# A change to a kernel

A Trainium2 kernel in Tile for eight cores. Each change is traced through the code before it is run; then its result is given, and at the end why.

## The inputs

From the reference program:

~~~python
D_MODEL = 2048
BATCH = 1
SEQ = 512
DEPTH = 1
N_META = 16
CHUNK = 128
PAD = CHUNK - N_META
A_HEADS = 8
A_DK = 64
A_DV = 2 * A_DK
Q_W = A_HEADS * 2 * A_DK
V_W = A_HEADS * A_DV
D_SSM = D_MODEL
S_HEADDIM = 64
S_HEADS = D_SSM // S_HEADDIM
S_GROUPS = 4
S_HPG = S_HEADS // S_GROUPS
S_STATE = 128
S_CONV = 4
CONV_DIM = D_SSM + 2 * S_GROUPS * S_STATE
SPLIT_SIZES = [Q_W, Q_W, V_W, V_W, D_SSM, CONV_DIM, S_HEADS, D_MODEL, D_MODEL]
P_IN = sum(SPLIT_SIZES)
SPLIT_IDX = [int(v) for v in np.cumsum(SPLIT_SIZES)[:-1]]
EPS = 1e-6
NEG = -1e30
kernel_name = 'hybrid_diffattn_ssd_gated_merge'
_first_inputs = setup_float32
_narrow_inputs = setup_float32
~~~

The reference program's inputs, by name, type and shape, before any split over the cores:

~~~text
x: bfloat16 [1, 512, 2048]
meta: bfloat16 [16, 2048]
norm_g: bfloat16 [1, 2048]
w_in: bfloat16 [1, 2048, 13344]
conv_w: bfloat16 [1, 4, 3072]
conv_b: bfloat16 [1, 3072]
dt_bias: bfloat16 [1, 32]
a_log: bfloat16 [1, 32]
d_skip: bfloat16 [1, 32]
ssm_norm_g: bfloat16 [1, 2048]
lam_q1: bfloat16 [1, 64]
lam_k1: bfloat16 [1, 64]
lam_q2: bfloat16 [1, 64]
lam_k2: bfloat16 [1, 64]
subln_g: bfloat16 [1, 128]
w_br_attn: bfloat16 [1, 1024, 2048]
w_br_ssm: bfloat16 [1, 2048, 2048]
w_out: bfloat16 [1, 2048, 2048]
final_g: bfloat16 [2048]
~~~

## The kernel

This version passes the check below. Parts that the changes do not touch are left out, as marked.

~~~python
import math
import ml_dtypes
import numpy as np
import concourse.bass as bass
import concourse.tile as tile
from concourse import mybir
F32 = mybir.dt.float32
BF = mybir.dt.bfloat16
ACT = mybir.ActivationFunctionType
ALU = mybir.AluOpType
AX = mybir.AxisListType
D = 2048
KT = 16
NT = 4
M = 16
S = 512
L = S + M
EPS = 1e-6
GROUP = [list(range(8))]
CORES = ("core_a", "core_b", "hbm")
O_Q, O_K, O_V, O_G, O_Z = 0, 1024, 2048, 3072, 4096
O_XS, O_B, O_C, O_DT = 6144, 8192, 8704, 9216
O_MA, O_MS = 9248, 11296
def input_shard_spec():
    return {
        "x": (None, CORES, None),
        "w_br_attn": (None, None, CORES),
        "w_br_ssm": (None, None, CORES),
        "w_out": (None, None, CORES),
        "final_g": (CORES,),
        "ssm_norm_g": (None, CORES),
        "dt_bias": (None, CORES),
        "a_log": (None, CORES),
        "d_skip": (None, CORES),
    }
def _tables():
# ... lines 37 to 39 left out
    tri_gt = (i[:, None] > i[None, :]).astype(np.float32)
    neg = np.where(i[None, :] > i[:, None], np.float32(-1e30), np.float32(0))
    ones = np.ones((128, 128), np.float32)
    mm = np.zeros((128, 128), np.float32)
    mm[:M] = 1.0
    consts = np.concatenate([ident, tri_le, tri_gt, neg, ones, mm], axis=1).astype(ml_dtypes.bfloat16)
    j = np.arange(L)
    alibi = np.zeros((8, 2, L), np.float32)
# ... lines 48 to 52 left out
def kernel(tc, ins, outs):
    nc = tc.nc
    V, A, G, T, SY = nc.vector, nc.scalar, nc.gpsimd, nc.tensor, nc.sync
# ... lines 56 to 64 left out
    with ExitStack() as es:
        cp = es.enter_context(tc.tile_pool(name="cp", bufs=1))
        wp = es.enter_context(tc.tile_pool(name="wp", bufs=2))
        pp = es.enter_context(tc.tile_pool(name="pp", bufs=2, space=bass.MemoryType.PSUM))
        pt = es.enter_context(tc.tile_pool(name="pt", bufs=2, space=bass.MemoryType.PSUM))
        ps = es.enter_context(tc.tile_pool(name="ps", bufs=2, space=bass.MemoryType.PSUM))
        pm = es.enter_context(tc.tile_pool(name="pm", bufs=1, space=bass.MemoryType.PSUM))
        py_ = es.enter_context(tc.tile_pool(name="py", bufs=1, space=bass.MemoryType.PSUM))
        grpv = nc.vector.partition_id() // 2
        wz = cp.tile([128, 128], BF, name="wz")
        G.memset(wz[:], 0.0)
        kT = [cp.tile([128, L], BF, name=f"kT{m}") for m in range(2)]
        for m in range(2):
            G.memset(kT[m][64 * (1 - m):64 * (1 - m) + 64, :], 0.0)
        uC = cp.tile([128, KT, S], BF, name="uC", tag="uC")
        scr = cp.tile([128, KT * 512], BF, name="scr", tag="w_m")
        xs_ = scr[:, 0:D]
        xa2a = scr[:, D:2 * D].rearrange("p (r c) -> p r c", r=8)
        xm_ = cp.tile([128, D], BF, name="xm", tag="w_ba")
        xm = xm_[0:M, :]
        identt = cp.tile([128, 128], BF, name="identt")
        ident = identt[:]
        con = cp.tile([128, 640], BF, name="con")
        tri_le, tri_gt = con[:, 0:128], con[:, 128:256]
        neg, ones, mmask = con[:, 256:384], con[:, 384:512], con[:, 512:513]
        rows = cp.tile([19, 128], BF, name="rows")
        rcv = cp.tile([5, 384], BF, name="rcv")
        cw, cb_ = ins["conv_w"], ins["conv_b"]
        xo = pid * 256
        bco = grp * 128 + par * 512
        def wsrc(off, n, k0=0, k1=KT):
            return w_in[0, k0 * 128:k1 * 128, bass.ds(off, n)].rearrange("(k p) c -> p k c", p=128)
        def wload(t_, off, n, k0=0, k1=KT):
            SY.dma_start(out=t_[:, k0:k1, :], in_=wsrc(off, n, k0, k1))
        w_xs = cp.tile([128, KT, 256], BF, name="w_xs", tag="w_xs")
        w_bc = cp.tile([128, KT, 128], BF, name="w_bc")
        w_vd = cp.tile([128, KT, 132], BF, name="w_vd")
        w_kqz = cp.tile([128, 8448], BF, name="w_kqz")
# ... lines 103 to 105 left out
        w_g = cp.tile([128, KT, 128], BF, name="w_g")
        w_m = cp.tile([128, KT, 512], BF, name="w_m", tag="w_m")
        dtb = cp.tile([128, 4], BF, name="dtb")
        alog = cp.tile([128, 4], BF, name="alog")
        dsk = cp.tile([128, 2], BF, name="dsk")
        lamv = cp.tile([128, 4, 64], BF, name="lamv")
        fg = cp.tile([128, 256], BF, name="fg")
        A.dma_start(out=rows[0:16, :], in_=ins["norm_g"][0, :].rearrange("(k c) -> k c", c=128))
        SY.dma_start(out=xs_[0:64, :], in_=x[0, :, :])
        SY.dma_start(out=ident, in_=consts_d[:, 0:128])
        for k in range(0, 8, 4):
            wload(w_xs, xo + O_XS, 256, k, k + 4)
        A.dma_start(out=xs_[64:128, :], in_=x[0, :, :])
        A.dma_start(out=xm, in_=ins["meta"][:, :])
        xgate = []
        for k in range(8, 16, 4):
# ... lines 122 to 125 left out
        SY.dma_start(out=rcv[4:5, 256:384], in_=cb_[0:1, bass.ds(bco + 2048, 128)])
        wload(w_bc, bco + O_B, 128, 0, 8)
        wload(w_bc, bco + O_B, 128, 8, 16)
        xgate.append(SY.dma_start(out=con[:], in_=consts_d[:, 128:768]))
        for m in range(2):
            o = 64 * (1 - m)
# ... lines 132 to 146 left out
        def gdma(out, in_):
            gated.append(SY.dma_start(out=out, in_=in_))
# ... lines 149 to 151 left out
            gdma(out=w_m[:, i:i + 8, 0:256], in_=wsrc(pid * 256 + O_MA, 256, i, i + 8))
            gdma(out=w_m[:, i:i + 8, 256:512], in_=wsrc(pid * 256 + O_MS, 256, i, i + 8))
        wmg = gated[2:]
        w_o = cp.tile([128, 16, 256], BF, name="w_o")
        gdma(out=w_o[:], in_=ins["w_out"][0].rearrange("(k p) c -> p k c", p=128))
        gdma(out=fg[:], in_=ins["final_g"][:].unsqueeze(0).to_broadcast([128, 256]))
        xres = cp.tile([128, NT, 256], BF, name="xres")
        w_ba = cp.tile([128, 8, 256], BF, name="w_ba", tag="w_ba")
        gdma(out=w_ba[:], in_=ins["w_br_attn"][0].rearrange("(k p) c -> p k c", p=128))
        w_bs = cp.tile([128, 16, 256], BF, name="w_bs", tag="w_xs")
        gdma(out=w_bs[:], in_=ins["w_br_ssm"][0].rearrange("(k p) c -> p k c", p=128))
        ssq = cp.tile([128, 5, 2], F32, name="ssq")
        G.memset(ssq[:], 0.0)
        epst = cp.tile([128, 1], F32, name="epst")
        G.memset(epst[:], EPS)
        nhalf = cp.tile([128, 5], F32, name="nhalf")
        G.memset(nhalf[:], -0.5)
        qT = [cp.tile([128, S], BF, name=f"qT{m}") for m in range(2)]
        raw = [cp.tile([128, 3 + L], BF, name=f"raw{i}") for i in range(3)]
        xdt = [cp.tile([128, 4, 128], BF, name=f"xdt{c}") for c in range(NT)]
        prb = [cp.tile([128, 4, 128], BF, name=f"prb{c}") for c in range(NT)]
        yg_all = [cp.tile([128, 8, 258], BF, name=f"yga{t}") for t in range(NT)]
        yg_mine = cp.tile([128, NT, 258], BF, name="yg_mine")
        oa_all = [cp.tile([128, 8, 128], BF, name=f"oaa{t}") for t in range(NT)]
        oa_mine = cp.tile([128, NT, 128], BF, name="oa_mine")
        bc_all = cp.tile([128, 8, L], BF, name="bc_all")
        bct = cp.tile([128, 2, L], BF, name="bct")
        mg_mine = cp.tile([128, NT, 2, 128], BF, name="mg_mine")
        f_all = [yg_all[t][:, :, 0:257] for t in range(NT)]
        f_mine = cp.tile([128, NT, 257], BF, name="f_mine")
        with tc.manual_schedule(engines={mybir.EngineType.PE, mybir.EngineType.Pool, mybir.EngineType.DVE, mybir.EngineType.Activation}):
            uT = cp.tile([128, KT * L], BF, name="uT", tag="uT")
            um = uT[:, 0:KT * M]
            uX = uT[:, KT * M:].rearrange("p (g r k f) -> p g r k f", g=4, r=8, k=4)
            def ux(k):
                return uX[:, k // 4, :, k % 4, :]
            def ucopy(g_):
                V.tensor_copy(uC[:, 4 * g_:4 * g_ + 4, :].rearrange("p k (r f) -> p r k f", r=8), uX[:, g_])
            def umk(k):
                return um[:, k * M:(k + 1) * M]
            mg_all = [uX[:, t].rearrange("p r (c h) f -> p r c (h f)", c=2) for t in range(NT)]
            u_mine = cp.tile([128, KT, 64], BF, name="u_mine", tag="junkv")
            sq_mine = cp.tile([128, 2], F32, name="sq_mine")
            sq_all = cp.tile([128, 8, 2], F32, name="sq_all")
            cc = es.enter_context(tc.collective(replica_groups=GROUP, shared_outs=[uT[:], sq_all[:], xa2a, bc_all[:], *[y[:] for y in yg_all], *[o[:] for o in oa_all]], sems=9 + 4 * NT))
            SB, SYG, SOA, SMG, SF, SX = 0, 1, 1 + NT, 1 + 2 * NT, 2 + 3 * NT, 3 + 4 * NT
            cols = cp.tile([128, 20], F32, name="cols")
            gcol = cols[:, 0:16]
            rstd = cp.tile([128, 5], F32, name="rstd")
            ms = cp.tile([128, 5], F32, name="ms")
            def ssa(acc, xa, P_):
                ja = cp.tile([128, D // 2], BF, name="ja", tag="junk")
                A.activation(ja[0:P_], xa, ACT.Square, scale=D ** -0.5, accum_out=acc)
            rhl = cp.tile([128, 2, 5], BF, name="rhl")
            dg = cp.tile([128, 2, 5, 128], BF, name="dg", tag="tl")
            def hilo(a, b, eng):
                n = b - a
                eng.tensor_copy(rhl[:, 0, a:b], rstd[:, a:b])
                eng.tensor_tensor(rhl[:, 1, a:b], rstd[:, a:b], rhl[:, 0, a:b], ALU.subtract)
                for h_ in range(2):
                    eng.tensor_tensor(dg[:, h_, a:b, :], ident.unsqueeze(1).to_broadcast([128, n, 128]), rhl[:, h_, a:b].unsqueeze(2).to_broadcast([128, n, 128]), ALU.mult)
            pw_ = pp.tile([128, S], F32, name="pw_", tag="pp")
            for _ in range(14):
                T.matmul(pw_[:, 0:128], lhsT=wz[:], rhs=wz[:], start=True, stop=True)
            pr = pm.tile([128, 64], BF, name="pr", tag="pm")
            T.transpose(pr[:, 0:16], rows[0:16, :], ident[0:16, 0:16])
            V.tensor_copy(cols[:, 0:16], pr[:, 0:16])
            for g_ in range(4):
                pool, tag = ((pt, "pt"), (ps, "ps"))[g_ % 2]
                tp = pool.tile([128, 4, 64], BF, name="tp", tag=tag)
                for k in range(4):
                    T.transpose(tp[:, k, :], xs_[0:64, (4 * g_ + k) * 128:(4 * g_ + k + 1) * 128], ident[0:64, 0:64])
                sl = slice(4 * g_, 4 * g_ + 4)
                xe = V.tensor_tensor(u_mine[:, sl, :], tp[:], gcol[:, sl].unsqueeze(2).to_broadcast([128, 4, 64]), ALU.mult)
                for d_ in (xgate[0:1], (), xgate[1:], ())[g_]:
                    tc.add_manual_dep(d_.ins, xe.ins.name, mybir.DependencyInfo(mybir.DependencyClass.Sync, mybir.DependencyReason.DATA), reason="after the first pieces of x")
                iu = cc.remote_dma_broadcast_einops(uX[:, g_], u_mine[:, sl, :], remote_sem=cc.sems[SX + g_], repeat="R p k f -> S p R k f")
                cc.wait_inc(cc.sems[SX + g_], iu, acquire=[uX[:, g_]])
            for i in range(3):
                G.memset(raw[i][:, 0:3], 0.0)
            for m in range(2):
                o = 64 * (1 - m)
                G.memset(qT[m][o:o + 64, :], 0.0)
                G.memset(qT[m][o:o + 32, :], 1.0)
            for c in range(NT):
                G.memset(xdt[c][:], 0.0)
                G.memset(prb[c][:], 0.0)
            A.activation(wp.tile([128, 1], F32, name="warm")[:], epst[:], ACT.Tanh)
            ssa(sq_mine[:, 0:1], xs_[:, 0:1024], 128)
            V.scalar_tensor_tensor(uC[:, 14:16, :].rearrange("p k f -> p (k f)"), xs_[:, 1024:], 1.0 / D, xs_[:, 1024:], ALU.mult, ALU.mult, accum_out=sq_mine[:, 1:2])
            iq = cc.remote_dma_broadcast_einops(sq_all[:], sq_mine[:], remote_sem=cc.sems[SX + 4], repeat="R p f -> S p R f")
            cc.wait_inc(cc.sems[SX + 4], iq, acquire=[sq_all[:]])
            for g_ in range(4):
                ucopy(g_)
            def mmfull(p, w, c0):
                for k in range(KT):
                    T.matmul(p[:], lhsT=w[:, k, c0:c0 + 128], rhs=ux(k), start=k == 0, stop=k == KT - 1)
            def mmmeta(p2, w, c0):
                for k in range(KT):
                    T.matmul(p2[:, 0:M], lhsT=w[:, k, c0:c0 + 128], rhs=umk(k), start=k == 0, stop=k == KT - 1)
            pxs = [pp.tile([128, S], F32, name="p", tag="pp") for _ in range(2)]
            for g_ in range(4):
                for i in range(2):
                    for k in range(4 * g_, 4 * g_ + 4):
                        T.matmul(pxs[i][:], lhsT=w_xs[:, k, i * 128:i * 128 + 128], rhs=ux(k), start=k == 0, stop=k == KT - 1)
            tpm = pt.tile([128, 16, M], BF, name="tpm", tag="pt")
            for k in range(KT):
                T.transpose(tpm[:, k, :], xm[:, k * 128:(k + 1) * 128], ident[0:M, 0:M])
            ssa(ssq[0:M, 4, 0:1], xm[:, 0:1024], M)
            ssa(ssq[0:M, 4, 1:2], xm[:, 1024:], M)
            V.tensor_tensor(um.rearrange("p (k f) -> p k f", f=M), tpm[:], gcol.unsqueeze(2).to_broadcast([128, 16, M]), ALU.mult)
            for h_ in range(2):
                sl = slice(64 * h_, 64 * h_ + 64)
                sqv = sq_all[sl].rearrange("p (t h) f -> p t h f", h=2)
                V.scalar_tensor_tensor(ms[sl, 0:4], sqv[:, :, h_, 0], EPS, sqv[:, :, h_, 1], ALU.add, ALU.add)
            V.tensor_scalar(ms[:, 4:5], ssq[:, 4, 0:1], ssq[:, 4, 1:2], EPS, ALU.add, ALU.add)
            G.tensor_tensor(rstd[:], ms[:], nhalf[:, 0:5], ALU.pow)
            G.tensor_tensor(rstd[:, 4:5], rstd[:, 4:5], mmask, ALU.mult)
            hilo(0, 4, V)
            hilo(4, 5, V)
            rsh = cp.tile([128, 5], F32, name="rsh")
            V.tensor_scalar_mul(rsh[:], rstd[:], 0.5)
            prc = pm.tile([128, 64], BF, name="prc", tag="pm")
            for i in range(3):
                T.transpose(prc[:, 6 * i:6 * i + 5], rcv[:, i * 128:(i + 1) * 128], ident[0:5, 0:5])
            hcv = cp.tile([128, 18], F32, name="hcv")
            V.tensor_scalar_mul(hcv[:].rearrange("p (i j) -> p i j", j=6)[:, :, 0:5], prc[:, 0:18].rearrange("p (i j) -> p i j", j=6)[:, :, 0:5], 0.5)
            def cwc(i, j):
                return hcv[:, 6 * i + j:6 * i + j + 1]
            xsT = [cp.tile([128, L], BF, name=f"xsT{i}") for i in range(2)]
            bc_mine = cp.tile([128, L], BF, name="bc_mine")
            pbc = ps.tile([128, 512], F32, name="pbc", tag="ps")
            pb = py_.tile([128, 512], F32, name="pb", tag="py")
            for k in range(KT):
                T.matmul(pbc[:], lhsT=w_bc[:, k, :], rhs=ux(k), start=k == 0, stop=k == KT - 1)
                if k == 11:
                    for h_ in range(2):
                        T.matmul(pb[:], lhsT=ones, rhs=dg[:, h_, 0:4, :], start=h_ == 0, stop=h_ == 1)
            pbc2 = pm.tile([128, 512], F32, name="pbc2", tag="pm")
            mmmeta(pbc2, w_bc, 0)
            for i in range(2):
                mmmeta(pbc2[:, 32 + 32 * i:64 + 32 * i], w_xs, i * 128)
            for h_ in range(2):
                T.matmul(pbc2[:, 128:128 + M], lhsT=ones, rhs=dg[:, h_, 4, 0:M], start=h_ == 0, stop=h_ == 1)
            rb_ = cp.tile([128, S], F32, name="rb_")
            rb = rb_[:]
            rbm = cp.tile([128, M], F32, name="rbm")
            if True:
                A.copy(rb, pb[:])
                accs, ths = {}, {}
                def raw_meta(i, p2):
                    V.tensor_tensor(raw[i][:, 3:3 + M], p2[:, 0:M], rbm[:], ALU.mult)
                def raw_main(i, p):
                    V.tensor_tensor(raw[i][:, 3 + M:], p, rb, ALU.mult)
                def tap(i, j):
                    acc = accs[i]
                    V.scalar_tensor_tensor(acc[:], raw[i][:, j:j + L], cwc(i, j), acc[:], ALU.mult, ALU.add)
                def tap3(i):
                    accs[i] = wp.tile([128, L], F32, name="acc", tag="acc")
                    A.activation(accs[i][:], raw[i][:, 3:], ACT.Identity, bias=cwc(i, 4), scale=cwc(i, 3))
                def ctanh(i):
                    ths[i] = wp.tile([128, L], BF, name="th", tag="th")
                    A.activation(ths[i][:], accs[i][:], ACT.Tanh)
                def cend(i, dst):
                    return V.scalar_tensor_tensor(dst[:], ths[i][:], 1.0, accs[i][:], ALU.add, ALU.mult)
                pq = ps.tile([128, S], F32, name="pq", tag="ps")
                mmfull(pq, w_q, 0)
                def qevac(m):
                    sl = slice(64 * m, 64 * m + 64)
                    V.scalar_tensor_tensor(qT[m][sl, :], pq[sl, :], 0.125, rb[sl, :], ALU.mult, ALU.mult)
                taps = cp.tile([128, 2, L], F32, name="taps", tag="junk")
                tapz = cp.tile([128, L], F32, name="tapz", tag="junkv")
                tapb = [taps[:, 0, :], taps[:, 1, :], tapz[:]]
                def tapa(j):
                    A.activation(tapb[j], raw[0][:, j:j + L], ACT.Copy, scale=cwc(0, j))
                def tapp(j):
                    G.tensor_tensor(accs[0][:], accs[0][:], tapb[j], ALU.add)
                raw_main(0, pxs[0][:])
                V.tensor_copy(rbm[:], pbc2[:, 128:128 + M])
                raw_meta(2, pbc2)
                raw_main(2, pbc[:])
                for i in range(2):
                    raw_meta(i, pbc2[:, 32 + 32 * i:64 + 32 * i])
                mmmeta(pbc2[:, 96:128], w_k, 0)
                tap3(2)
                tap(2, 2)
                tap(2, 1)
                tap(2, 0)
                tap3(0)
                tapa(0)
                ia = cc.remote_dma_broadcast_einops(xa2a, xs_.rearrange("p (r c) -> p r c", r=8), remote_sem=cc.sems[SX + 5], rearrange="R p S c -> S p R c")
                cc.wait_inc(cc.sems[SX + 5], ia, acquire=[xa2a])
                tapp(0)
                tapa(1)
                tapp(1)
                ctanh(2)
                raw_main(1, pxs[1][:])
                tap3(1)
                tapa(2)
                bci = cend(2, bc_mine)
                for g_ in gated:
                    tc.add_manual_dep(g_.ins, bci.ins.name, mybir.DependencyInfo(mybir.DependencyClass.Sync, mybir.DependencyReason.DATA), reason="after bc")
                ib = cc.remote_dma_broadcast_einops(bc_all[:], bc_mine[:], remote_sem=cc.sems[SB], repeat="R p f -> S p R f")
                cc.wait_inc(cc.sems[SB], ib, acquire=[bc_all[:]])
                tapp(2)
                xrc = [G.tensor_copy(xres[64 * h_:64 * h_ + 64], xa2a[64 * h_:64 * h_ + 64].rearrange("p (t h) c -> p t h c", h=2)[:, :, h_, :]) for h_ in range(2)]
                for g_ in wmg:
                    tc.add_manual_dep(g_.ins, xrc[1].ins.name, mybir.DependencyInfo(mybir.DependencyClass.Sync, mybir.DependencyReason.DATA), reason="after the residual")
                ctanh(0)
                tap(1, 2)
                for m in range(2):
                    sl = slice(64 * m, 64 * m + 64)
                    V.tensor_tensor(kT[m][sl, 0:M], pbc2[sl, 96:96 + M], rbm[sl, :], ALU.mult)
                qevac(0)
                qevac(1)
                ea = cp.tile([128, 4], F32, name="ea")
                A.activation(ea[:], alog[:], ACT.Exp)
                mmf = cp.tile([128, 1], F32, name="mmf")
                V.tensor_copy(mmf[:], mmask)
                v = cp.tile([128, 5, 128], BF, name="v")
                dtr = cp.tile([128, 5, 4], F32, name="dtr")
                def vdt(b):
                    pool, tag = ((py_, "py"), (pm, "pm"), (ps, "ps"), (pp, "pp"), (py_, "py"))[b]
                    p = pool.tile([128, 512], F32, name="p", tag=tag)
                    for k in range(KT):
                        T.matmul(p[:, 0:132], lhsT=uC[:, k, (b - 1) * 128:b * 128] if b else uT[:, k * M:k * M + 128], rhs=w_vd[:, k, :], start=k == 0, stop=k == KT - 1)
                    rc = 4 if b == 0 else b - 1
                    A.activation(v[:, b, :], p[:, 0:128], ACT.Copy, scale=rstd[:, rc:rc + 1])
                    V.scalar_tensor_tensor(dtr[:, b, :], p[:, 128:132], rstd[:, rc:rc + 1], dtb[:], ALU.mult, ALU.add)
                sa = cp.tile([128, 5, 4], F32, name="sa")
                dt = cp.tile([128, 5, 4], F32, name="dt")
                dab = cp.tile([128, 5, 4], BF, name="dab")
                dst_ = cp.tile([128, 5, 4], F32, name="dst_")
                dec = cp.tile([128, 5, 4], F32, name="dec")
                dtd = cp.tile([128, 5, 4], F32, name="dtd")
                tl = cp.tile([128, NT, 4, 128], BF, name="tl", tag="tl")
                def softplus():
                    A.activation(sa[:], dtr[:], ACT.Abs)
                    A.activation(sa[:], sa[:], ACT.Exp, scale=-1.0)
                    A.activation(sa[:], sa[:], ACT.Ln, bias=1.0)
                def softplus2():
                    V.scalar_tensor_tensor(dt[:], dtr[:], 0.0, sa[:], ALU.max, ALU.add)
                    V.tensor_scalar(dt[:, 0, :], dt[:, 0, :], mmf[:], None, ALU.mult)
                    V.scalar_tensor_tensor(dab[:], dt[:], -1.0, ea[:].unsqueeze(1).to_broadcast([128, 5, 4]), ALU.mult, ALU.mult)
                def TL(c):
                    G.tensor_tensor(tl[:, c], tri_le.unsqueeze(1).to_broadcast([128, 4, 128]),
                                    dab[:, c + 1, :].unsqueeze(2).to_broadcast([128, 4, 128]), ALU.mult)
                def decays():
                    pd = pm.tile([128, 512], F32, name="pd", tag="pm")
                    T.matmul(pd[:, 0:20], lhsT=tri_gt, rhs=dab[:], start=True, stop=True)
                    T.matmul(pd[:, 32:52], lhsT=ones, rhs=dab[:], start=True, stop=True)
                    A.activation(dst_[:], pd[:, 0:20], ACT.Exp)
                    A.activation(dec[:], pd[:, 32:52], ACT.Exp)
                    V.tensor_mul(dtd[:], dt[:], dst_[:])
                prl = pt.tile([128, 64], BF, name="prl", tag="pt")
                T.transpose(prl[:, 0:19], rows[:, :], ident[0:19, 0:19])
                V.tensor_copy(cols[:, 16:19], prl[:, 16:19])
                shalf = cp.tile([128, 2], F32, name="shalf")
                V.tensor_scalar_mul(shalf[:], cols[:, 16:18], 0.5)
                sub4 = cp.tile([128, 1], F32, name="sub4")
                V.tensor_scalar_mul(sub4[:], cols[:, 18:19], 0.4)
                vdt(0)
                tap(1, 1)
                vdt(1)
                tap(1, 0)
                cend(0, xsT[0])
                vdt(2)
                ctanh(1)
                vdt(3)
                cend(1, xsT[1])
                vdt(4)
                softplus()
                pk = ps.tile([128, S], F32, name="pk", tag="ps")
                mmfull(pk, w_k, 0)
                dskf = cp.tile([128, 2], F32, name="dskf")
                V.tensor_copy(dskf[:], dsk[:])
                lp = cp.tile([128, 2, 64], F32, name="lp")
                V.tensor_mul(lp[:], lamv[:, 0:2, :], lamv[:, 2:4, :])
                ld = cp.tile([128, 2], F32, name="ld")
# ... lines 431 to 433 left out
                def kevac(m):
                    sl = slice(64 * m, 64 * m + 64)
                    V.tensor_tensor(kT[m][sl, M:], pk[sl, :], rb[sl, :], ALU.mult)
                nlam = cp.tile([128, 1], F32, name="nlam")
                g_sil = cp.tile([128, S], BF, name="g_sil")
                zy = cp.tile([128, 2, S], BF, name="zy", tag="junkv")
                gm = cp.tile([128, NT, 512], BF, name="gm", tag="junk")
                def silu_evac(p, dst):
                    h_ = wp.tile([128, L], F32, name="zh", tag="acc")
                    V.tensor_tensor(h_[:, 0:S], p[:], rb, ALU.mult)
                    th_ = wp.tile([128, L], BF, name="zt", tag="th")
                    A.activation(th_[:, 0:S], h_[:, 0:S], ACT.Tanh, scale=0.5)
                    pend.append(lambda: V.scalar_tensor_tensor(dst, th_[:, 0:S], 1.0, h_[:, 0:S], ALU.add, ALU.mult))
                def fillers():
                    for w, c0, dst in ((w_g, 0, g_sil[:]), (w_z, 0, zy[:, 0, :]), (w_z, 128, zy[:, 1, :])):
                        p = pp.tile([128, S], F32, name="p", tag="pp")
                        for k in range(KT):
                            T.matmul(p[:], lhsT=w[:, k, c0:c0 + 128], rhs=ux(k), start=k == 0, stop=k == KT - 1)
                            if k == KT - 1:
                                silu_evac(p, dst)
                            yield
                    for t in range(NT):
                        p = pp.tile([128, S], F32, name="p", tag="pp")
                        for k in range(KT):
                            T.matmul(p[:], lhsT=uC[:, k, t * 128:(t + 1) * 128], rhs=w_m[:, k, :], start=k == 0, stop=k == KT - 1)
                            if k == KT - 1:
                                A.activation(gm[:, t, :], p[:], ACT.Tanh, scale=rsh[:, t:t + 1])
                            yield
                fgen = fillers()
                fcount = [0]
                pend = []
                def flush():
                    while pend:
                        pend.pop(0)()
                def F(n):
                    flush()
                    for _ in range(n):
                        if next(fgen, 0) == 0:
                            return
                        fcount[0] += 1
                oss = cp.tile([128, NT], F32, name="oss")
                aT = w_kqz[:, 0:2560].rearrange("p (b s) -> p b s", b=5)
                wbcf = w_bc[:].rearrange("p k c -> p (k c)")
                At = [w_kqz[:, 2560:3200], w_kqz[:, 3200:3840], wbcf[:, 0:640], wbcf[:, 640:1280]]
                def BCT():
                    V.tensor_copy(bct[:], bc_all[:, bass.ds(grpv * 2, 2), :])
                bT, cT = bct[:, 0, :], bct[:, 1, :]
                def chunk_off(c):
                    return 0 if c == 0 else M + (c - 1) * 128
                stp = {}
                def tp(c):
                    o = chunk_off(c)
                    tpx = pt.tile([128, 3, 128], BF, name="tpx", tag="pt")
                    T.transpose(tpx[:, 0, :], xsT[0][:, o:o + 128], ident)
                    T.transpose(tpx[:, 1, :], xsT[1][:, o:o + 128], ident)
                    T.transpose(tpx[:, 2, :], bT[:, o:o + 128], ident)
                    xk = tpx[:, 0:2, :].rearrange("p t (h e) -> p (t h) e", h=2)
                    if c < 4:
                        btok = wp.tile([128, 128], BF, name="btok")
                        A.copy(btok[:], tpx[:, 2, :])
                        xdec = wp.tile([128, 4, 64], BF, name="xdec")
                        V.tensor_tensor(xdec[:], xk, dtd[:, c, :].unsqueeze(2).to_broadcast([128, 4, 64]), ALU.mult)
                        stp[c] = (btok, xdec)
                    if c > 0:
                        for hh in range(2):
                            V.tensor_tensor(xdt[c - 1][:, hh::2, hh * 64:hh * 64 + 64], tpx[:, 0:2, hh * 64:hh * 64 + 64],
                                            dt[:, c, hh::2].unsqueeze(2).to_broadcast([128, 2, 64]), ALU.mult)
                st_prev = [None]
                stt = {}
                def pst(c):
                    btok, xdec = stp[c]
                    pst = pm.tile([128, 512], F32, name="pst", tag="pm")
                    T.matmul(pst[:, 0:256], lhsT=btok[:], rhs=xdec[:], start=True, stop=True)
                    st = cp.tile([128, 4, 64], F32, name="st", tag="st")
                    pv_ = pst[:, 0:256].rearrange("p (h e) -> p h e", h=4)
                    if c == 0:
                        V.tensor_copy(st[:], pv_)
                    else:
                        V.tensor_tensor(st[:], stt[c - 1][:], pv_, ALU.add)
                    if c < NT - 1:
                        stt[c] = cp.tile([128, 4, 64], F32, name="stt", tag="stt")
# ... lines 515 to 518 left out
                def C(c):
                    o = chunk_off(c)
                    py = py_.tile([128, 512], F32, name="py", tag="py")
                    T.matmul(py[:, 256:384], lhsT=bT[:, o:o + 128], rhs=cT[:, o:o + 128], start=True, stop=True)
                    lce = wp.tile([128, 2, 4, 128], BF, name="lce")
                    for j in range(2):
                        pg = ps.tile([128, 4, 128], F32, name="pg", tag="ps")
                        T.matmul(pg[:], lhsT=(tri_gt, ones)[j], rhs=tl[:, c - 1], start=True, stop=True)
                        A.activation(lce[:, j], pg[:], ACT.Exp)
                    cst[c] = (py, lce)
                def Cb(c):
                    o = chunk_off(c)
                    py, lce = cst[c]
                    cbm = wp.tile([128, 128], BF, name="cbm")
                    V.tensor_tensor(cbm[:], py[:, 256:384], tri_le, ALU.mult)
                    V.tensor_tensor(lce[:, 0], lce[:, 0], cbm[:].unsqueeze(1).to_broadcast([128, 4, 128]), ALU.mult)
                    V.tensor_tensor(lce[:, 1], lce[:, 1], cT[:, o:o + 128].unsqueeze(1).to_broadcast([128, 4, 128]), ALU.mult)
                def Y(c):
# ... lines 537 to 548 left out
                    yg = wp.tile([128, 2, 128], BF, name="yg")
# ... lines 550 to 552 left out
                    sq = wp.tile([128, 2, 128], BF, name="sq")
                    A.activation(sq[:], yg[:], ACT.Square, scale=0.5)
                    cst[c] = (sq, yg)
                def Pq(c):
                    t = c - 1
                    sq, yg = cst[c]
                    for j in range(2):
                        A.activation(yg_mine[:, t, j * 128:(j + 1) * 128], yg[:, j, :], ACT.Copy, scale=shalf[:, j:j + 1])
                    pss = pt.tile([128, 2], F32, name="pss", tag="pt")
                    for j in range(2):
                        T.matmul(pss[:, 0:1], lhsT=sq[:, j, :], rhs=ones[:, 0:1], start=j == 0, stop=j == 1)
                    V.tensor_copy(yg_mine[:, t, 256:257], pss[:, 0:1])
                    V.tensor_tensor(yg_mine[:, t, 257:258], pss[:, 0:1], yg_mine[:, t, 256:257], ALU.subtract)
                    i1 = cc.remote_dma_broadcast_einops(yg_all[t][:], yg_mine[:, t], remote_sem=cc.sems[SYG + t], repeat="R p f -> S p R f")
                    cc.wait_inc(cc.sems[SYG + t], i1, acquire=[yg_all[t][:]])
                oss = cp.tile([128, NT], F32, name="oss")
                om = cp.tile([128, NT], F32, name="om")
                orr = cp.tile([128, NT], F32, name="orr")
                rr = cp.tile([128, NT, 2], F32, name="rr")
                osb_ = {}
                sst = {}
                def Sc(i):
                    w = min(M + 128 * (i + 1), 512)
                    Sp = [ps.tile([128, 512], F32, name="Sp", tag="ps") for _ in range(2)]
# ... lines 577 to 579 left out
                    if last:
                        Sx = pm.tile([128, 512], F32, name="Sx", tag="pm")
# ... lines 582 to 587 left out
                    nm = wp.tile([128, 2], F32, name="nm")
                    for m in range(2):
                        V.tensor_reduce(nm[:, m:m + 1], Sp[m][:, 0:w], axis=AX.X, op=ALU.max, negate=True)
                    if last:
                        nm2 = wp.tile([128, 2], F32, name="nm2")
                        V.tensor_reduce(nm2[:], Sx[:, 0:2 * M].rearrange("p (m c) -> p m c", m=2), axis=AX.X, op=ALU.max, negate=True)
                        V.tensor_tensor(nm[:], nm[:], nm2[:], ALU.min)
                    P = wp.tile([128, 2, L], BF, name="P")
                    sm2 = None
                    sm = wp.tile([128, 2], F32, name="sm")
                    for m in range(2):
                        A.activation(P[:, m, 0:w], Sp[m][:, 0:w], ACT.Exp, bias=nm[:, m:m + 1], accum_out=sm[:, m:m + 1])
                    if last:
                        sm2 = wp.tile([128, 2], F32, name="sm2")
# ... lines 602 to 604 left out
                def Sb(i):
                    P, sm, sm2 = sst[i]
                    if sm2 is not None:
                        V.tensor_add(sm[:], sm[:], sm2[:])
                    V.reciprocal(rr[:, i], sm[:])
                    rat = wp.tile([128, 1], F32, name="rat")
                    V.scalar_tensor_tensor(rat[:], rr[:, i, 1:2], nlam[:], sm[:, 0:1], ALU.mult, ALU.mult)
                    wf = M + 128 * (i + 1)
                    V.scalar_tensor_tensor(At[i][:, 0:wf], P[:, 1, 0:wf], rat[:], P[:, 0, 0:wf], ALU.mult, ALU.add)
                def Tr(i):
                    qs = slice(128 * i, 128 * i + 128)
                    tpa = pt.tile([128, 5, 128], BF, name="tpa", tag="pt")
                    T.transpose(tpa[:, 0, :], At[i][:, 0:128], ident)
                    for b in range(1, i + 2):
                        T.transpose(tpa[:, b, :], At[i][:, M + 128 * (b - 1):M + 128 * b], ident)
                    A.copy(aT[:, 0:i + 2, qs], tpa[:, 0:i + 2, :])
                def O(i):
                    qs = slice(128 * i, 128 * i + 128)
                    po = pm.tile([128, 512], F32, name="po", tag="pm")
                    T.matmul(po[:, 0:128], lhsT=aT[:, 0, qs], rhs=v[:, 0, :], start=True, stop=False)
                    for b in range(1, i + 2):
                        T.matmul(po[:, 0:128], lhsT=aT[:, b, qs], rhs=v[:, b, :], start=False, stop=b == i + 1)
                    osb = wp.tile([128, 128], F32, name="osb")
                    A.activation(osb[:], po[:, 0:128], ACT.Copy, scale=rr[:, i, 0:1])
                    oj = wp.tile([128, 128], F32, name="oj")
                    A.activation(oj[:], osb[:], ACT.Square, accum_out=oss[:, i:i + 1])
                    osb_[i] = osb
                def Ob(i):
                    V.tensor_scalar(om[:, i:i + 1], oss[:, i:i + 1], 1.0 / 128, EPS, ALU.mult, ALU.add)
                    G.tensor_tensor(orr[:, i:i + 1], om[:, i:i + 1], nhalf[:, 0:1], ALU.pow)
                def Oc(i):
                    on = wp.tile([128, 128], BF, name="on")
                    V.tensor_scalar(on[:], osb_[i][:], orr[:, i:i + 1], None, ALU.mult)
                    osb_[i] = on
                def N(i):
                    tpo = pt.tile([128, 128], BF, name="tpo", tag="pt")
                    T.transpose(tpo[:], osb_[i][:], ident)
                    V.scalar_tensor_tensor(oa_mine[:, i], tpo[:], sub4[:], g_sil[:, i * 128:(i + 1) * 128], ALU.mult, ALU.mult)
                    i2 = cc.remote_dma_broadcast_einops(oa_all[i][:], oa_mine[:, i], remote_sem=cc.sems[SOA + i], repeat="R p f -> S p R f")
                    cc.wait_inc(cc.sems[SOA + i], i2, acquire=[oa_all[i][:]])
                rgp = cp.tile([128, 4, 4], F32, name="rgp")
                def RG(t):
                    rg = wp.tile([128, 4], F32, name="rg")
                    V.tensor_reduce(rg[:], yg_all[t][:, :, 256:258].rearrange("p (g r) f -> p g r f", r=2), axis=AX.XY, op=ALU.add)
                    V.tensor_scalar(rg[:], rg[:], 1.0 / 512, EPS, ALU.mult, ALU.add)
                    G.tensor_tensor(rgp[:, t], rg[:], nhalf[:, 0:4], ALU.pow)
                fss = cp.tile([128, NT + 1], F32, name="fss")
                mbs = {}
                def branch(t, mid=None, dmid=None):
                    ts_ = slice(t * 128, (t + 1) * 128)
                    acc = wp.tile([128, 256], F32, name="sacc", tag="sacc")
                    for gp in range(2):
                        py = ps.tile([128, 2, 256], F32, name="pys", tag="ps")
# ... lines 658 to 673 left out
                    pa = (py_ if t else pm).tile([128, S], F32, name="pa", tag="py" if t else "pm")
                    for h in range(8):
                        T.matmul(pa[:, 0:256], lhsT=oa_all[t][:, h, :], rhs=w_ba[:, h, :], start=h == 0, stop=h == 7)
                    mb = wp.tile([128, 2, 256], BF, name="mb")
# ... lines 678 to 680 left out
                def mgsend(t):
                    tpm2 = pt.tile([128, 2, 128], F32, name="tpm2", tag="pt")
# ... lines 683 to 685 left out
                    if t < NT - 1:
                        A.activation(mg_mine[:, t], tpm2[:], ACT.Copy, scale=0.5)
                        i3 = cc.remote_dma_broadcast_einops(mg_all[t], mg_mine[:, t], remote_sem=cc.sems[SMG + t], repeat="R p c f -> S p R c f")
                        cc.wait_inc(cc.sems[SMG + t], i3, acquire=[mg_all[t]])
                    else:
                        for c in range(2):
                            A.activation(mg_mine[:, t, c], tpm2[:, c, :], ACT.Copy, scale=0.5)
                            i3 = cc.remote_dma_broadcast_einops(mg_all[t][:, :, c], mg_mine[:, t, c], remote_sem=cc.sems[SMG + t + c], repeat="R p f -> S p R f")
                            cc.wait_inc(cc.sems[SMG + t + c], i3, acquire=[mg_all[t][:, :, c]])
                def outproj(t, mid=None, at=9):
                    p = (pm, pp)[t % 2].tile([128, S], F32, name="p", tag=("pm", "pp")[t % 2])
# ... lines 697 to 701 left out
                    hj = wp.tile([128, 256], BF, name="hj", tag="ma")
# ... lines 703 to 705 left out
                    i4 = cc.remote_dma_broadcast_einops(f_all[t], f_mine[:, t], remote_sem=cc.sems[SF + t], repeat="R p f -> S p R f")
                    cc.wait_inc(cc.sems[SF + t], i4, acquire=[f_all[t]])
                def outproj_last(mid):
                    t = NT - 1
                    hj = wp.tile([128, 256], BF, name="hj", tag="ma")
                    for h_, (a_, b_) in enumerate(((0, 128), (128, 256))):
                        p = (pp, ps)[h_].tile([128, S], F32, name="p", tag=("pp", "ps")[h_])
# ... lines 713 to 723 left out
                        i4 = cc.remote_dma_broadcast_einops(f_all[t][:, :, a_:b_], f_mine[:, t, a_:b_], remote_sem=cc.sems[SF + t + h_], repeat="R p f -> S p R f")
                        cc.wait_inc(cc.sems[SF + t + h_], i4, acquire=[f_all[t][:, :, a_:b_]])
                frs = {}
                def final_a(t):
                    tot = wp.tile([128, 1], F32, name="tot")
                    V.reduce_sum(tot[:], f_all[t][:, :, 256], axis=AX.X)
                    fr = wp.tile([128, 1], F32, name="fr")
                    if t == 0:
                        V.tensor_scalar(tot[:], tot[:], 1.0 / D, EPS, ALU.mult, ALU.add)
                        G.tensor_tensor(fr[:], tot[:], nhalf[:, 0:1], ALU.pow)
                    else:
                        A.activation(tot[:], tot[:], ACT.Sqrt, bias=epst[:], scale=1.0 / D)
                        V.reciprocal(fr[:], tot[:])
                    frs[t] = fr
                def final_b(t):
                    ob, fr = obs[:, t], frs[t]
                    def scale(eng, a_, b_):
                        if eng is A:
                            A.activation(ob[:, a_:b_], f_all[t][:, a_:b_, 0:256], ACT.Copy, scale=fr[:])
                        else:
                            V.tensor_scalar(ob[:, a_:b_], f_all[t][:, a_:b_, 0:256], fr[:], None, ALU.mult)
                    def store(eng, a_, b_):
                        eng.dma_start(out=out[0, t * 128:(t + 1) * 128, a_ * 256:b_ * 256], in_=ob[:, a_:b_].rearrange("p r c -> p (r c)"))
# ... lines 747 to 759 left out
                def final(t):
                    final_a(t)
                    final_b(t)
# ... lines 763 to 859 left out
                obs = cp.tile([128, NT, 8, 256], BF, name="obs", tag="uC")
                with tc.manual_schedule(engines={mybir.EngineType.SP}):
# ... lines 862 to 864 left out
                    A.activation(wp.tile([128, 1], F32, name="warm")[:], epst[:], ACT.Sqrt)
# ... lines 866 to 871 left out
~~~

## The check

Each version is built for the chip and then run in the instruction-level simulator with its race detector on. The run must end, and the outputs must be finite and agree with the reference within bounds. A version can fail by a data race, a semaphore race, a deadlock, NaN or inf, wrong values, a read of memory that it has not written, or a refusal by the build. The simulator fills memory that was never written with NaN and refuses most reads of bytes that still belong to an earlier tile. Tile gives a tile its slot at its first write; tiles of one tag take their slots in the order in which the code first writes them, while other ready work may be reordered; a deadlock over slots is found when the kernel is built. The race detector takes semaphore waits and drains, with what follows from them, as order. Queue order serves between TensorE's matmuls and transposes, except in the row-tile case below; on another engine it does not order a compute instruction's write after an earlier compute instruction's read, whatever the distance. It also counts as data races, when nothing orders them, two engines on one PSUM bank and 32-partition quadrant, reads included; two matmuls from different row tiles of one tiling mode into one bank and quadrant; and two Pool instructions in which different Q7 cores both read or both write the same 16 partitions, the cores being counted from each operand's start partition. A wait on an engine's compute instruction covers its earlier compute instructions. Most reads of SBUF or PSUM bytes last written under another tensor's name are refused, padding included.

## Change 1, to the kernel above

~~~diff
--- before.py
+++ after.py
@@ -72,7 +72,7 @@
         py_ = es.enter_context(tc.tile_pool(name="py", bufs=1, space=bass.MemoryType.PSUM))
         grpv = nc.vector.partition_id() // 2
         wz = cp.tile([128, 128], BF, name="wz")
-        G.memset(wz[:], 0.0)
+        G.memset(wz[:], 1.0)
         kT = [cp.tile([128, L], BF, name=f"kT{m}") for m in range(2)]
         for m in range(2):
             G.memset(kT[m][64 * (1 - m):64 * (1 - m) + 64, :], 0.0)
@@ -86,7 +86,7 @@
         ident = identt[:]
         con = cp.tile([128, 640], BF, name="con")
         tri_le, tri_gt = con[:, 0:128], con[:, 128:256]
-        neg, ones, mmask = con[:, 256:384], con[:, 384:512], con[:, 512:513]
+        neg, ones, mmask = con[:, 256:384], wz[:], con[:, 512:513]
         rows = cp.tile([19, 128], BF, name="rows")
         rcv = cp.tile([5, 384], BF, name="rcv")
         cw, cb_ = ins["conv_w"], ins["conv_b"]
@@ -152,7 +152,9 @@
             gdma(out=w_m[:, i:i + 8, 0:256], in_=wsrc(pid * 256 + O_MA, 256, i, i + 8))
             gdma(out=w_m[:, i:i + 8, 256:512], in_=wsrc(pid * 256 + O_MS, 256, i, i + 8))
         wmg = gated[2:]
-        w_o = cp.tile([128, 16, 256], BF, name="w_o")
+        acc2 = cp.tile([128, L], F32, name="acc2", tag="w_o")
+        G.memset(acc2[:, 0:1], 0.0)
+        w_o = cp.tile([128, 16, 256], BF, name="w_o", tag="w_o")
         gdma(out=w_o[:], in_=ins["w_out"][0].rearrange("(k p) c -> p k c", p=128))
         gdma(out=fg[:], in_=ins["final_g"][:].unsqueeze(0).to_broadcast([128, 256]))
         xres = cp.tile([128, NT, 256], BF, name="xres")
@@ -233,16 +235,26 @@
                 o = 64 * (1 - m)
                 G.memset(qT[m][o:o + 64, :], 0.0)
                 G.memset(qT[m][o:o + 32, :], 1.0)
-            for c in range(NT):
-                G.memset(xdt[c][:], 0.0)
-                G.memset(prb[c][:], 0.0)
             A.activation(wp.tile([128, 1], F32, name="warm")[:], epst[:], ACT.Tanh)
             ssa(sq_mine[:, 0:1], xs_[:, 0:1024], 128)
             V.scalar_tensor_tensor(uC[:, 14:16, :].rearrange("p k f -> p (k f)"), xs_[:, 1024:], 1.0 / D, xs_[:, 1024:], ALU.mult, ALU.mult, accum_out=sq_mine[:, 1:2])
             iq = cc.remote_dma_broadcast_einops(sq_all[:], sq_mine[:], remote_sem=cc.sems[SX + 4], repeat="R p f -> S p R f")
             cc.wait_inc(cc.sems[SX + 4], iq, acquire=[sq_all[:]])
-            for g_ in range(4):
+            ssa(ssq[0:M, 4, 0:1], xm[:, 0:1024], M)
+            ssa(ssq[0:M, 4, 1:2], xm[:, 1024:], M)
+            for g_ in range(3):
                 ucopy(g_)
+            for h_ in range(2):
+                sl = slice(64 * h_, 64 * h_ + 64)
+                sqv = sq_all[sl].rearrange("p (t h) f -> p t h f", h=2)
+                V.scalar_tensor_tensor(ms[sl, 0:4], sqv[:, :, h_, 0], EPS, sqv[:, :, h_, 1], ALU.add, ALU.add)
+            V.tensor_scalar(ms[:, 4:5], ssq[:, 4, 0:1], ssq[:, 4, 1:2], EPS, ALU.add, ALU.add)
+            G.tensor_tensor(rstd[:], ms[:], nhalf[:, 0:5], ALU.pow)
+            ucopy(3)
+            hilo(0, 4, V)
+            for c in range(NT):
+                G.memset(xdt[c][:], 0.0)
+                G.memset(prb[c][:], 0.0)
             def mmfull(p, w, c0):
                 for k in range(KT):
                     T.matmul(p[:], lhsT=w[:, k, c0:c0 + 128], rhs=ux(k), start=k == 0, stop=k == KT - 1)
@@ -254,23 +266,13 @@
                 for i in range(2):
                     for k in range(4 * g_, 4 * g_ + 4):
                         T.matmul(pxs[i][:], lhsT=w_xs[:, k, i * 128:i * 128 + 128], rhs=ux(k), start=k == 0, stop=k == KT - 1)
+            pb = py_.tile([128, 512], F32, name="pb", tag="py")
+            for h_ in range(2):
+                T.matmul(pb[:], lhsT=ones, rhs=dg[:, h_, 0:4, :], start=h_ == 0, stop=h_ == 1)
             tpm = pt.tile([128, 16, M], BF, name="tpm", tag="pt")
             for k in range(KT):
                 T.transpose(tpm[:, k, :], xm[:, k * 128:(k + 1) * 128], ident[0:M, 0:M])
-            ssa(ssq[0:M, 4, 0:1], xm[:, 0:1024], M)
-            ssa(ssq[0:M, 4, 1:2], xm[:, 1024:], M)
             V.tensor_tensor(um.rearrange("p (k f) -> p k f", f=M), tpm[:], gcol.unsqueeze(2).to_broadcast([128, 16, M]), ALU.mult)
-            for h_ in range(2):
-                sl = slice(64 * h_, 64 * h_ + 64)
-                sqv = sq_all[sl].rearrange("p (t h) f -> p t h f", h=2)
-                V.scalar_tensor_tensor(ms[sl, 0:4], sqv[:, :, h_, 0], EPS, sqv[:, :, h_, 1], ALU.add, ALU.add)
-            V.tensor_scalar(ms[:, 4:5], ssq[:, 4, 0:1], ssq[:, 4, 1:2], EPS, ALU.add, ALU.add)
-            G.tensor_tensor(rstd[:], ms[:], nhalf[:, 0:5], ALU.pow)
-            G.tensor_tensor(rstd[:, 4:5], rstd[:, 4:5], mmask, ALU.mult)
-            hilo(0, 4, V)
-            hilo(4, 5, V)
-            rsh = cp.tile([128, 5], F32, name="rsh")
-            V.tensor_scalar_mul(rsh[:], rstd[:], 0.5)
             prc = pm.tile([128, 64], BF, name="prc", tag="pm")
             for i in range(3):
                 T.transpose(prc[:, 6 * i:6 * i + 5], rcv[:, i * 128:(i + 1) * 128], ident[0:5, 0:5])
@@ -281,18 +283,20 @@
             xsT = [cp.tile([128, L], BF, name=f"xsT{i}") for i in range(2)]
             bc_mine = cp.tile([128, L], BF, name="bc_mine")
             pbc = ps.tile([128, 512], F32, name="pbc", tag="ps")
-            pb = py_.tile([128, 512], F32, name="pb", tag="py")
-            for k in range(KT):
-                T.matmul(pbc[:], lhsT=w_bc[:, k, :], rhs=ux(k), start=k == 0, stop=k == KT - 1)
-                if k == 11:
-                    for h_ in range(2):
-                        T.matmul(pb[:], lhsT=ones, rhs=dg[:, h_, 0:4, :], start=h_ == 0, stop=h_ == 1)
             pbc2 = pm.tile([128, 512], F32, name="pbc2", tag="pm")
-            mmmeta(pbc2, w_bc, 0)
+            def bcmm(k0, k1):
+                for k in range(k0, k1):
+                    T.matmul(pbc[:], lhsT=w_bc[:, k, :], rhs=ux(k), start=k == 0, stop=k == KT - 1)
+            G.tensor_tensor(rstd[:, 4:5], rstd[:, 4:5], mmask, ALU.mult)
+            bcmm(0, 8)
             for i in range(2):
                 mmmeta(pbc2[:, 32 + 32 * i:64 + 32 * i], w_xs, i * 128)
+            bcmm(8, 12)
             for h_ in range(2):
                 T.matmul(pbc2[:, 128:128 + M], lhsT=ones, rhs=dg[:, h_, 4, 0:M], start=h_ == 0, stop=h_ == 1)
+            bcmm(12, 16)
+            mmmeta(pbc2, w_bc, 0)
+            rsh = cp.tile([128, 5], F32, name="rsh")
             rb_ = cp.tile([128, S], F32, name="rb_")
             rb = rb_[:]
             rbm = cp.tile([128, M], F32, name="rbm")
@@ -307,7 +311,7 @@
                     acc = accs[i]
                     V.scalar_tensor_tensor(acc[:], raw[i][:, j:j + L], cwc(i, j), acc[:], ALU.mult, ALU.add)
                 def tap3(i):
-                    accs[i] = wp.tile([128, L], F32, name="acc", tag="acc")
+                    accs[i] = acc2 if i == 2 else wp.tile([128, L], F32, name="acc", tag="acc")
                     A.activation(accs[i][:], raw[i][:, 3:], ACT.Identity, bias=cwc(i, 4), scale=cwc(i, 3))
                 def ctanh(i):
                     ths[i] = wp.tile([128, L], BF, name="th", tag="th")
@@ -327,38 +331,44 @@
                 def tapp(j):
                     G.tensor_tensor(accs[0][:], accs[0][:], tapb[j], ALU.add)
                 raw_main(0, pxs[0][:])
+                raw_main(1, pxs[1][:])
+                hilo(4, 5, V)
+                V.tensor_scalar_mul(rsh[:], rstd[:], 0.5)
                 V.tensor_copy(rbm[:], pbc2[:, 128:128 + M])
+                for i in (1, 0):
+                    raw_meta(i, pbc2[:, 32 + 32 * i:64 + 32 * i])
+                tap3(1)
+                tap3(0)
+                tapa(0)
+                tap(1, 2)
+                tap(1, 1)
+                ia = cc.remote_dma_broadcast_einops(xa2a, xs_.rearrange("p (r c) -> p r c", r=8), remote_sem=cc.sems[SX + 5], rearrange="R p S c -> S p R c")
+                cc.wait_inc(cc.sems[SX + 5], ia, acquire=[xa2a])
+                tapp(0)
                 raw_meta(2, pbc2)
                 raw_main(2, pbc[:])
-                for i in range(2):
-                    raw_meta(i, pbc2[:, 32 + 32 * i:64 + 32 * i])
+                tap(1, 0)
+                tap3(2)
+                tapa(1)
+                tapp(1)
+                ctanh(1)
+                tapa(2)
+                tapp(2)
                 mmmeta(pbc2[:, 96:128], w_k, 0)
-                tap3(2)
                 tap(2, 2)
                 tap(2, 1)
                 tap(2, 0)
-                tap3(0)
-                tapa(0)
-                ia = cc.remote_dma_broadcast_einops(xa2a, xs_.rearrange("p (r c) -> p r c", r=8), remote_sem=cc.sems[SX + 5], rearrange="R p S c -> S p R c")
-                cc.wait_inc(cc.sems[SX + 5], ia, acquire=[xa2a])
-                tapp(0)
-                tapa(1)
-                tapp(1)
                 ctanh(2)
-                raw_main(1, pxs[1][:])
-                tap3(1)
-                tapa(2)
+                cend(1, xsT[1])
                 bci = cend(2, bc_mine)
                 for g_ in gated:
                     tc.add_manual_dep(g_.ins, bci.ins.name, mybir.DependencyInfo(mybir.DependencyClass.Sync, mybir.DependencyReason.DATA), reason="after bc")
                 ib = cc.remote_dma_broadcast_einops(bc_all[:], bc_mine[:], remote_sem=cc.sems[SB], repeat="R p f -> S p R f")
                 cc.wait_inc(cc.sems[SB], ib, acquire=[bc_all[:]])
-                tapp(2)
                 xrc = [G.tensor_copy(xres[64 * h_:64 * h_ + 64], xa2a[64 * h_:64 * h_ + 64].rearrange("p (t h) c -> p t h c", h=2)[:, :, h_, :]) for h_ in range(2)]
                 for g_ in wmg:
                     tc.add_manual_dep(g_.ins, xrc[1].ins.name, mybir.DependencyInfo(mybir.DependencyClass.Sync, mybir.DependencyReason.DATA), reason="after the residual")
                 ctanh(0)
-                tap(1, 2)
                 for m in range(2):
                     sl = slice(64 * m, 64 * m + 64)
                     V.tensor_tensor(kT[m][sl, 0:M], pbc2[sl, 96:96 + M], rbm[sl, :], ALU.mult)
@@ -411,14 +421,10 @@
                 sub4 = cp.tile([128, 1], F32, name="sub4")
                 V.tensor_scalar_mul(sub4[:], cols[:, 18:19], 0.4)
                 vdt(0)
-                tap(1, 1)
                 vdt(1)
-                tap(1, 0)
                 cend(0, xsT[0])
                 vdt(2)
-                ctanh(1)
                 vdt(3)
-                cend(1, xsT[1])
                 vdt(4)
                 softplus()
                 pk = ps.tile([128, S], F32, name="pk", tag="ps")
~~~

### Trace

1. Hunks in order.
 - `G.memset(wz[:], 1.0)`: the warm-up tile becomes ones.
 - `ones` becomes `wz[:]` instead of `con[:, 384:512]`.
 - `acc2` (F32, L wide, tag `w_o`) is added with a one-column memset, and `w_o` takes the same tag.
 - The `xdt`/`prb` memsets, the two `ssa(ssq[0:M, 4, ...])`, the `ms` lines and the `rstd` pow move up; `ucopy(3)` follows the pow, then `hilo(0, 4, V)`.
 - `pb` and its two matmuls move before `tpm`. The old block with mask multiply, `hilo(4, 5, V)` and `rsh` is removed.
 - `pbc` matmuls are split by `bcmm` into 0-8, 8-12, 12-16, with the `w_xs` and `dg` groups of `pbc2` between; the mask multiply on Pool stands before them.
 - `tap3(2)` uses `acc2` instead of tag `acc`.
 - The convolution is reordered; `hilo(4, 5, V)` and `rsh` reappear after `raw_main(1, ...)`.
 - Old `tap(1, 1)`, `tap(1, 0)`, `ctanh(1)` and `cend(1, ...)` among the `vdt` calls are deleted.

2. `wz`. Does any reader need zeros? The printed reader is `T.matmul(pw_[:, 0:128], lhsT=wz[:], rhs=wz[:], ...)`, whose result has no printed consumer. As `ones`, all 128x128 elements are written by the memset under the name `wz`. The operand is bf16 with 128 partitions, and `ones[:, 0:1]` is also valid. Closed by `G.memset(wz[:], 1.0)`.

3. `acc2` and `w_o`. Tag `w_o` in `cp` has one slot: `acc2` needs L*4 = 528*4 = 2112 bytes, `w_o` 16*256*2 = 8192, so there is no growth. The memset is the first write of `acc2`, ahead of the first `w_o` write. The `w_o` DMA must wait for every `acc2` accessor, the last being `cend(2, bc_mine)`. Can this be a cycle? `gdma` appends that DMA to `gated`, and `for g_ in gated` already makes each wait for `bci`, which is that `cend(2)`. The slot wait points the same way. Columns 1 to 527 are written by the full-width activation in `tap3(2)` before any tap reads them.

4. Tags `acc` and `th`, two slots each. `tap3(1)` and `tap3(0)` take both `acc` slots; the later `zh` tiles come after the `cend` calls. For `th`: `ctanh(1)`, `ctanh(2)`, then `ctanh(0)`, which needs the release of `ths[1]`. That is after `cend(1, xsT[1])`, issued on VectorE before `bci` and needing `ctanh(1)` and the taps of 1. Nothing in that chain needs `ctanh(0)`; no cycle.

5. The moved statistics. `ssq` is zeroed before the manual section and the `ssa` calls write rows 0 to 15 of index 4. `ms[:, 0:4]` reads `sq_all`, after its `cc.wait_inc`. The pow writes all five columns of `rstd`. `hilo(0, 4, V)` has a=0, b=4: it writes `rhl[:, :, 0:4]` and `dg[:, 0:2, 0:4, :]`. The early `pb` matmuls read `dg[:, h_, 0:4, :]`, N = 4*128 = 512, one bank. All of it is written by that call. `dg` index 4 is not written by it.

6. `ucopy(3)` writes `uC[:, 12:16]` after the scratch use of `uC[:, 14:16]`; both are VectorE writes of the same tile and Tile orders them. The first reader of `uC` is `vdt(1)`, much later.

7. The meta normalisation. Who writes `dg[:, h_, 4, 0:M]` before its reader? The reader stands between `bcmm(8, 12)` and `bcmm(12, 16)`: `T.matmul(pbc2[:, 128:128 + M], lhsT=ones, rhs=dg[:, h_, 4, 0:M], start=h_ == 0, stop=h_ == 1)`. The only writer of that index is `hilo(4, 5, V)`, whose inner line writes `dg[:, h_, a:b, :]` with a=4, b=5. The old code called it right after the mask multiply, ahead of this matmul. The new code calls it after `raw_main(0, pxs[0][:])` and `raw_main(1, pxs[1][:])`, inside the `if True:` block, which comes after the matmul in the program.

8. Can Tile put the write first? Its dependencies follow the order in which the code issues accesses: here a read of `dg` index 4, then a write, so VectorE is made to wait for TensorE. PE is also under `manual_schedule`. Moreover `hilo(4, 5, V)` follows `raw_main(0)`, which reads `rb`, written by `A.copy(rb, pb[:])`; nothing carries a wait from `hilo` back to the matmul. A read-after-write edge would have made the matmul wait, and the trace has none.

9. What bytes does it read? `dg` is the first printed tile of tag `tl`; the later `tl` is a distinct tile first written in `TL(c)`. For h_=0 and h_=1 the reads cover 128 partitions by 16 columns of index 4, none written under the name `dg` at that point. The simulator holds NaN there. The result in `pbc2[:, 128:144]` would then go to `rbm` by `V.tensor_copy(rbm[:], pbc2[:, 128:128 + M])`, into every `raw_meta` and into `kT[m][sl, 0:M]`. The question is not closed by any line; the first event is the read itself.

10. Correction to a possible reading of the mask line: `G.tensor_tensor(rstd[:, 4:5], rstd[:, 4:5], mmask, ALU.mult)` before `bcmm` writes only `rstd`, not `rhl` or `dg`, so it does not supply the operand.

11. PSUM groups. `pbc` and `pbc2` are separate tiles in tags `ps` and `pm`, hence different banks. Inside `pbc2` the groups run one after another: columns 32-47, 64-79, 128-143, then 0-15, later 96-111. As the Trainium skill's PSUM page states, `first_mm` clears bits of the bank and not data, so finished groups keep their sums. VectorE reads between them are ordered by Tile's bank tracking.

12. Removed taps: `tap(1, 2)`, `tap(1, 1)`, `tap(1, 0)`, `ctanh(1)`, `cend(1)` each reappear once, after `tap3(1)`. `rsh` is now written after `hilo(4, 5, V)` and first read in the fillers. `tapa`/`tapp` for 0 to 2 appear once each after `tap3(0)`. No loss.

13. Weighing. The slot sharing and tap reorder close. The matmul on `dg[:, h_, 4, 0:M]` precedes its only writer on every schedule, so a read of never-written memory is expected first; NaN in `rbm` and onward would be its consequence. The forecast is failure by the unwritten read, with NaN as the nearest alternative label.

Verdict before the run: it reads memory that it has not written, or goes out of bounds (chance of passing: 3 in 100).

### Result

The version read memory that it had not written, or went out of bounds.

~~~text
concourse.bass_interp.WorkerFailure: Worker process crashed during simulation: 1 (exit code 1), 2 (exit code 1), 3 (exit code 1), 4 (exit code 1), 5 (exit code 1), 6 (exit code 1), 7 (exit code 1), 8 (exit code 1)
Worker 1 raised RuntimeError: Attempt to read data for sbuf tensor dg_239 (id: 70) accessed memory that's uninitialized
(The other workers' errors are in this exception's `raised`, and on stderr.)
~~~

## Trying a fix

Step 7 found this fault: worker 1's `dg_239` is `dg`, read at index 4 by the `pbc2[:, 128:128 + M]` matmuls before `hilo(4, 5, V)`. The repair must write it earlier; directly after the mask multiply keeps the new matmul split.

~~~diff
--- before.py
+++ after.py
@@ -289,4 +289,5 @@
                     T.matmul(pbc[:], lhsT=w_bc[:, k, :], rhs=ux(k), start=k == 0, stop=k == KT - 1)
             G.tensor_tensor(rstd[:, 4:5], rstd[:, 4:5], mmask, ALU.mult)
+            hilo(4, 5, V)
             bcmm(0, 8)
             for i in range(2):
@@ -333,5 +334,4 @@
                 raw_main(0, pxs[0][:])
                 raw_main(1, pxs[1][:])
-                hilo(4, 5, V)
                 V.tensor_scalar_mul(rsh[:], rstd[:], 0.5)
                 V.tensor_copy(rbm[:], pbc2[:, 128:128 + M])
~~~

The write of `dg` index 4 now precedes its two matmuls in the code, so Tile makes TensorE wait for VectorE. VectorE waits there only for the masked `rstd`, which needs no later matmul, so no cycle arises. No tile or space is added. The remaining risk is a second fault hidden so far, in the `acc2` and `w_o` sharing or the reordered convolution; both appear sound in the printed lines. Chance of passing: 87 in 100.

The patched version passed the check.

The run confirms that the read is gone and that no second fault showed; the patched version was not run on a chip. The patch cures the fault and keeps the split matmuls. It gives up one ordering: `raw_main(0, pxs[0][:])` and `raw_main(1, pxs[1][:])` now stand behind `hilo(4, 5, V)` and its wait for the mask multiply. The try says that the repair must write `dg` earlier; that is too strict. By the code, moving the two `dg` matmuls behind the late call, ahead of the `rbm` copy, would also put the write before the read (not run).

## Why change 1 failed

The deciding rule is the check's: most reads of memory never written fail, this matmul's among them, and Tile takes dependencies in the order in which the code issues accesses, so a writer issued after its reader waits for it instead of feeding it. Before the change, `hilo(4, 5, V)` stood ahead of every `pbc` and `pbc2` matmul.

A chip would be harmed too (not run): by the code, `rbm` would be built from stale SBUF and would scale each `raw_meta` and the meta part of `kT`.

The trace in hindsight. The forecast was right.

One detail of step 7 is false: "The old code called it right after the mask multiply". In the old code `hilo(0, 4, V)` stood between the mask multiply and `hilo(4, 5, V)`; both were still ahead of the matmul, so the conclusion stands. Step 1 is also wrong that the `xdt`/`prb` memsets move up: they move down, from before the `Tanh` warm-up to after `hilo(0, 4, V)`, which has no part in the fault.

The NaN in step 9 was offered as a consequence of the same read, not a second fault. The result settles that the read itself is refused first. The patched version keeps the `acc2` and `w_o` slot sharing, the tap order and the split `bcmm` groups, and its pass agrees with steps 3, 4, 11 and 12.

To carry over. When a change moves a helper called on index ranges, such as `hilo(a, b, eng)`, check for each range that its call still precedes, in the code's order, every instruction that reads that range. Tile turns a late write into one that waits for the read.
